# A change to a kernel

A Trainium2 kernel in raw Bass. Each change is traced through the code before it is run; then its result is given, and at the end why.

## The inputs

From the reference program:

~~~python
D_MODEL = 1024
BATCH = 1
SEQ = 512
DEPTH = 1
RWKV_HEAD_DIM = 64
RWKV_HEADS = D_MODEL // (2 * RWKV_HEAD_DIM)
RWKV_WIDTH = RWKV_HEADS * RWKV_HEAD_DIM
DECAY_LORA = 64
ICLR_LORA = 64
GATE_LORA = 128
GN_EPS = 64e-5
N_DIR = 2
DA_HEAD_DIM = 64
DA_HEADS = D_MODEL // (4 * DA_HEAD_DIM)
DA_V_DIM = 2 * DA_HEAD_DIM
DA_QK_WIDTH = DA_HEADS * 2 * DA_HEAD_DIM
DA_V_WIDTH = DA_HEADS * DA_V_DIM
SUBLN_EPS = 1e-5
Q_BLOCK = 128
ROPE_THETA = 500000.0
ROPE_DIM = DA_HEAD_DIM // 4
D_FF = 4 * D_MODEL
PLE_DIM = 256
N_BRANCH = 2
RMS_EPS = 1e-6
RWKV_COLS = 3 * RWKV_WIDTH + N_DIR * DECAY_LORA + N_DIR * ICLR_LORA + GATE_LORA
DA_COLS = 2 * DA_QK_WIDTH + DA_V_WIDTH
GATE_COLS = N_BRANCH * D_MODEL
IN_COLS = RWKV_COLS + DA_COLS + GATE_COLS
CTX_LEN = 256
GRID_W = 64
RET_HEADS = 4
RET_DK = 128
RET_DV = 128
RET_CHUNK = 128
RET_W = RET_HEADS * RET_DV
RET_SCALE = RET_DK ** -0.5
ATT_HEADS = 8
ATT_KV_HEADS = 2
ATT_GROUP = ATT_HEADS // ATT_KV_HEADS
ATT_HD = 64
EPS = 1e-6
def setup_inputs(seed=0):
    out = dict(first_inputs(seed))
    for name, value in second_inputs(seed + 1).items():
        if name != "x":
            out[name + "_2"] = value
    return out
def setup_inputs(seed=0):
    import zlib
    import numpy as np
    out = dict(_drawn_inputs(seed))
    spreads = {}
    factors = {'rwkv_w2': 8.0,
     'rwkv_a2': 7.043,
     'rwkv_k_k': 4.258,
     'rwkv_k_a': 3.56,
     'rwkv_ln_w': 4.355,
     'rwkv_ln_b': 8.0,
     'da_lk1': 5.232,
     'da_lq2': 5.833,
     'da_lk2': 8.0,
     'da_subln_w': 2.758,
     'norm_ple': 8.0,
     'c_ctx_2': 3.975,
     'norm1_g_2': 8.0,
     'norm2_g_2': 22.745,
     'ret_gn_g_2': 8.0,
     'q_norm_g_2': 8.0,
     'k_norm_g_2': 8.0,
     'final_norm_g_2': 7.596}
    for name, (base, spread) in spreads.items():
        noise = np.random.default_rng([zlib.crc32(name.encode()), seed]).standard_normal(out[name].shape)
        drawn = base * np.exp(spread * noise) if base else spread * noise
        out[name] = jnp.asarray(drawn.astype(out[name].dtype))
    for name, factor in factors.items():
        out[name] = (out[name] * factor).astype(out[name].dtype)
    return out
~~~

## The kernel

This version passes the check below. Parts that the changes do not touch are left out, as marked.

~~~python
from contextlib import ExitStack
import numpy as np
import concourse.bass as bass
from concourse import mybir
F32 = mybir.dt.float32
F32R = mybir.dt.float32r
ALU = mybir.AluOpType
ACT = mybir.ActivationFunctionType
AX_X = mybir.AxisListType.X
P = 128
D = 1024
T = 512
TC = 256
KT = D // P
TB = T // P
RW = 512
RT = RW // P
# ... lines 18 to 31 left out
KEYS = TC + T
# ... lines 33 to 70 left out
    before = [lambda row, col: row < col, lambda row, col: row > col]
# ... lines 72 to 126 left out
MOD_PARTS = 6
# ... lines 128 to 133 left out
class Program:
    def __init__(self, nc, ctx, dram):
        self.nc, self.ctx, self.dram = nc, ctx, dram
        self.pair = [ctx.enter_context(nc.psum_tensor(f"pair{i}", [P, 1024], F32)) for i in range(4)]
        self.bank = [self.pair[i // 2][:, 512 * (i % 2):512 * (i % 2) + 512] for i in range(8)]
# ... lines 139 to 154 left out
    def sem(self, name):
        return self.ctx.enter_context(self.nc.semaphore(name))
# ... lines 157 to 165 left out
    def room(self, start, end):
        at = [self.room_start + 1024 * start]
# ... lines 168 to 218 left out
    def dve(self, dve, n, bank, done):
        pass
# ... lines 221 to 226 left out
def gemm_block(pr, hi, lo, stages, first_ahead=(), pe_after=nothing, act_after=nothing, dve_after=nothing, sp_after=nothing,
# ... lines 228 to 230 left out
    pr.plan([stage.jobs[n] for stage, n in order])
    first, first_tile, tiles, end = pr.first_job, pr.first_tile, pr.taken - pr.first_tile, pr.taken
    behind()
    batches, at = [], 0
# ... lines 235 to 337 left out
        self.pr, self.Q, self.out_hi, self.out_lo = pr, Q, out_hi, out_lo
# ... lines 339 to 358 left out
        return self.pr.bank[7 if i in (1, 3) else 6]
# ... lines 360 to 365 left out
        pr, nc, s, Q = self.pr, self.pr.nc, self.s, self.Q
# ... lines 367 to 427 left out
        pr, nc, s = self.pr, self.pr.nc, self.s
# ... lines 429 to 470 left out
    def dve(self, dve, slot):
        pr, nc, s, Q, small = self.pr, self.pr.nc, self.s, self.Q, self.small
        lam, u = self.lam, self.unit(slot)
        if slot == 0:
            lp = pr.param("lam")
            for m in range(2):
                nc.vector.tensor_tensor(lam[:, m:m + 1], lp(2 * m), lp(2 * m + 1), ALU.mult).then_inc(s["lam_in"], 1)
        if slot == 4:
            dve.wait_ge(s["lam_exp"], 1)
            nc.vector.tensor_tensor(lam[:, 4:5], lam[:, 3:4], lam[:, 2:3], ALU.subtract).then_inc(s["lam_made"], 1)
            dve.wait_ge(s["lam_made"], 1)
            nc.vector.tensor_scalar_add(lam[:, 5:6], lam[:, 4:5], -LAMBDA_INIT).then_inc(s["lam_made"], 1)
            dve.wait_ge(s["lam_made"], 2)
        if u is not None:
            dve.wait_ge(s["score"], u + 1)
            for m in range(2):
                nc.vector.tensor_reduce(small[:, u % 2, m:m + 1], pr.bank[4 + m], AX_X, ALU.max, negate=True).then_inc(s["negmax"], 1)
        for i in self.turned_in(slot):
            q = Q[:, DA_ORDER[i], :]
            if i == 0:
                dve.wait_ge(s["table_in"], 16)
            dve.wait_ge(s["rot_done"], i + 1)
            nc.vector.tensor_tensor(self.turned[:, i % 2, :], self.turn_bank(i), self.table[:, 1, :], ALU.mult).then_inc(s["sin_made"], 1)
            nc.vector.tensor_tensor(q, q, self.table[:, 0, :], ALU.mult).then_inc(s["cos_made"], 1)
            dve.wait_ge(s["sin_made"], i + 1)
            dve.wait_ge(s["cos_made"], i + 1)
            nc.vector.tensor_tensor(q, q, self.turned[:, i % 2, :], ALU.add).then_inc(s["roped"], 1)
    def dve_late(self, dve, slot):
        pr, nc, s = self.pr, self.pr.nc, self.s
# ... lines 500 to 525 left out
        self.pr, self.jobs, self.Q, self.beside, self.norm, self.x_in, self.consts_in, self.rstd = (
            pr, jobs, Q, beside, norm, x_in, consts_in, rstd)
# ... lines 528 to 557 left out
    def dve(self, dve, n, bank, done):
        for k in self.SPLIT.get(n, ()):
            dve.wait_ge(self.x_in[k // 2], 16)
            self.norm.dve(dve, k)
        for k in self.SQUARED.get(n, ()):
            if 1 <= k < KT - 1:
                self.norm.dve_add(dve, k)
        self.beside.dve(dve, n)
        self.beside.dve_late(dve, n)
        if n == 2:
            self.norm.rstd_ready(dve)
            for m in range(2):
                self.out(dve, m, self.pr.bank[m], done - 2 + m)
        if n >= 2:
            self.out(dve, n, bank, done)
# ... lines 573 to 578 left out
        self.pr, self.jobs, self.U, self.pad, self.beside, self.spill, self.rstd = pr, jobs, U, pad, beside, spill, rstd
        self.gates, self.activations = gates, activations
        self.scaled, self.own, self.added, self.zeroed = (pr.opening("shift_" + k) for k in ("scaled", "own", "added", "zeroed"))
# ... lines 582 to 586 left out
        pr, nc = self.pr, self.pr.nc
# ... lines 588 to 597 left out
        pr, nc, pad, t = self.pr, self.pr.nc, self.pad, RWKV_ORDER[n]
# ... lines 599 to 603 left out
    def dve(self, dve, n, bank, done):
        if n == 0:
            for j in range(2):
                self.pr.nc.vector.memset(self.pad[:, j, 0:1], 0.0).then_inc(self.zeroed, 1)
                self.pr.nc.vector.memset(self.pad[:, j, T + 1:T + 2], 0.0).then_inc(self.zeroed, 1)
            dve.wait_ge(self.zeroed, 4)
        self.beside.dve(dve, 12 + n)
        if n:
            self.add(dve, n - 1)
        self.beside.dve_late(dve, 12 + n)
        dve.wait_ge(self.pr.job_done, done)
        if n >= 2:
            dve.wait_ge(self.added, 2 * (n - 1))
        self.pr.nc.vector.tensor_tensor(self.pad[:, n % 2, 1:T + 1], bank, self.rstd, ALU.mult).then_inc(self.scaled, 1)
        if n == len(self.jobs) - 3:
            self.gates.low(dve, 0)
        if n == len(self.jobs) - 1:
            self.add(dve, n)
# ... lines 622 to 624 left out
    def __init__(self, pr, x, x_hi=None, x_lo=None, gain=None):
        self.pr, self.x, self.gain, self.x_hi, self.x_lo = pr, x, gain, x_hi, x_lo
        self.use, self.split = pr.sum_uses, pr.sum_splits
# ... lines 628 to 636 left out
        pr, nc, u = self.pr, self.pr.nc, self.use
# ... lines 638 to 642 left out
    def dve(self, dve, k):
        if self.gain is not None:
            dve.wait_ge(self.pr.sum_hi, KT * self.split + k + 1)
            self.pr.nc.vector.scalar_tensor_tensor(self.x_lo[:, k, :], self.x[:, k, :], self.gain(k),
                                                   self.x_hi[:, k, :].bitcast(F32), ALU.mult, ALU.subtract)\
                .then_inc(self.pr.sum_lo, 1)
    def dve_add(self, dve, k):
        pr = self.pr
# ... lines 651 to 656 left out
        pr, nc, u = self.pr, self.pr.nc, self.use
# ... lines 658 to 669 left out
        pr, nc, u = self.pr, self.pr.nc, self.use
# ... lines 671 to 675 left out
        pr, nc, u = self.pr, self.pr.nc, self.use
# ... lines 677 to 679 left out
        pr, nc, u = self.pr, self.pr.nc, self.use
        act.wait_ge(pr.sum_done, u + 1)
        nc.scalar.activation(rstd, pr.bank[7], ACT.Ln, scale=1.0 / D, bias=pr.eps(0)).then_inc(pr.sum_log, 1)
    def finish_exp(self, act, rstd):
        pr, nc, u = self.pr, self.pr.nc, self.use
# ... lines 685 to 696 left out
        self.pr, self.x, self.rstd, self.out_gain, self.first = pr, x, rstd, out_gain, first
# ... lines 698 to 700 left out
        self.squared, self.added, self.summed, self.log, self.made = (
            lambda n: (pr.sum_squared, KT * u + n), lambda n: (pr.sum_added, (KT - 2) * u + n), lambda n: (pr.sum_done, u + n),
            lambda n: (pr.sum_log, u + n), lambda n: (pr.sum_rstd, u + n))
# ... lines 704 to 711 left out
        pr, nc = self.pr, self.pr.nc
# ... lines 713 to 725 left out
        pr, nc, cols = self.pr, self.pr.nc, self.cols(half)
# ... lines 727 to 731 left out
        pr, nc = self.pr, self.pr.nc
# ... lines 733 to 741 left out
        pr, nc, cols = self.pr, self.pr.nc, self.cols(half)
# ... lines 743 to 747 left out
    def dve(self, dve, i):
        for k in self.SCALES.get(self.steps[i], ()):
            self.scale(dve, k, 0)
# ... lines 751 to 763 left out
        pr, nc, u = self.pr, self.pr.nc, self.use
# ... lines 765 to 773 left out
    def dve(self, dve, k):
        pr, nc = self.pr, self.pr.nc
        if k == 0:
            for i in range(2):
                dve.wait_ge(self.shift_hi, i + 1)
                nc.vector.tensor_tensor(self.x_lo[:, :, 0, TC + i], self.shift, self.x_hi[:, :, 0, TC + i].bitcast(F32), ALU.subtract)\
                    .then_inc(self.shift_lo, 1)
        dve.wait_ge(pr.sum_hi, KT * self.split + k + 1)
        x, hi, lo = self.parts(k)
        nc.vector.scalar_tensor_tensor(lo, x, self.gain(k), hi.bitcast(F32), ALU.mult, ALU.subtract).then_inc(pr.sum_lo, 1)
def split_parts(x_hi, x_lo, n):
# ... lines 785 to 793 stand in the diff
        self.hi_made, self.lo_made, self.out, self.stored = (pr.sem("gate_" + k) for k in ("hi", "lo", "out", "stored"))
        self.back = [pr.sem(f"gate_back{i}") for i in range(2)]
        self.tiles, self.point_of, taken = [], {}, 0
        for point, n in enumerate(self.STEPS):
# ... lines 798 to 801 left out
            taken = end
        assert len(self.point_of) == self.JOBS
# ... lines 804 to 811 stand in the diff
    def weight(self, j):
        return self.pr.raw[:, (self.first + j) % RAW_SLOTS, :]
# ... lines 814 to 816 left out
        pr, nc = self.pr, self.pr.nc
        for at in self.tiles[point]:
# ... lines 819 to 832 left out
        pr = self.pr
# ... lines 834 to 841 left out
        pr = self.pr
# ... lines 843 to 845 left out
    def dve(self, dve, point):
        pr = self.pr
        for j in range(self.JOBS):
            if self.point_of[j] + 1 == point:
                dve.wait_ge(pr.job_done, pr.last_job[self.first + j])
                if j:
                    dve.wait_ge(self.stored, 16 * j)
                pr.nc.vector.tensor_tensor(self.staged, pr.bank[3], self.rstd, ALU.mult).then_inc(self.out, 1)
            if self.low_point(j) == point and j + 2 < self.JOBS:
                self.low(dve, j + 2)
# ... lines 856 to 865 left out
def rwkv_block(pr, U, w_lora, room, spare, gates, back, room_free, earlier):
    nc, c = pr.nc, pr.c
    with ExitStack() as ctx:
# ... lines 869 to 873 left out
        level = masks[:, 256:640].rearrange("p (l t) -> p l t", l=6)
# ... lines 875 to 877 left out
        for d in range(2):
# ... lines 879 to 881 left out
            E, R, X = td("e", [P, 8, 64]), td("right", [P, 8, P]), td("x", [P, 8, 64])
            fixed = dict(
                cum=room[:, 4 * d, :], sg=room[:, 4 * d + 1, :], aa=room[:, 4 * d + 2, :], pinv=room[:, 4 * d + 3, :],
                Lc=td("lc", [P, 8, 64]), X=X, E=E, Y=td("y", [P, 8, 64]), Y64=X, R=R,
                M=R[:, :, 0:64], A1=td("ma1", [P, 8, 64]), A2=td("ma2", [P, 8, 64]),
                Phi=R[:, :, 0:64], Z=E, BhN=td("bhn", [P, TB, P]), KhN=td("khn", [P, TB, P]))
# ... lines 888 to 890 left out
        both = lambda p: [(d, dirs[d][p % 2]) for d in range(2)]
        flat = lambda x: x.rearrange("p q t -> p (q t)")
# ... lines 893 to 908 left out
        def gram_part(d, part):
            return pr.pair[3 - d][:, :].rearrange("p (h b a t) -> p h b a t", h=2, b=TB, a=2)[:, :, :, part, :]
        def by_token(which, d):
            return which[:, d, :].unsqueeze(1).unsqueeze(1).to_broadcast([P, 2, TB, 64])
        def by_head(x):
            return x.rearrange("p (h b) t -> p h b t", h=2)
        ORDER = [list(range(NCH)), list(range(NCH))[::-1]]
# ... lines 916 to 921 stand in the diff
            def _(sp):
# ... lines 923 to 925 left out
                sp.wait_ge(s["exps"], 4 * RT)
                sp.wait_ge(s["bk"], 2 * RT)
                sp.wait_ge(s["scaled"], 8 * RT)
                sp.wait_ge(s["ksum"], RT)
# ... lines 930 to 935 left out
            def _(pe):
# ... lines 937 to 958 left out
                def prepare(p, slot):
                    if slot == 2:
                        pe.wait_ge(s["trout"], 6 * p)
# ... lines 962 to 972 left out
                def transposes(p, i):
# ... lines 974 to 978 left out
                    if i == 2:
                        pe.wait_ge(s["vout"], p + 1)
                        if p:
                            pe.wait_ge(s["bout"], p)
                    if i >= 3:
                        pe.wait_ge(s["trout"], 6 * p + i - 2)
# ... lines 985 to 988 left out
                def gram(p, d, left):
                    a = dirs[d][p % 2]
                    for b in range(TB):
                        for cc in range(2):
                            cols = slice((2 * b + cc) * CH, (2 * b + cc + 1) * CH)
                            for hh in range(2):
                                at = 512 * hh + P * b
# ... lines 996 to 1000 left out
                                else:
                                    last = nc.tensor.matmul(pr.pair[3 - d][rows64(cc), at:at + P].rearrange("p (a t) -> p a t", a=2),
                                                            a[left][rows64(hh), cols], a["RK"][rows64(hh), :, cols], start=True, stop=True)
                    last.then_inc(s["gram"], 1)
                def gram_l(p, d):
# ... lines 1006 to 1012 stand in the diff
                    pe.wait_ge(s["m"], 2 * p + 2)
                    pe.wait_ge(s["a2"], 2 * p + 2)
                    for hh, b in heads:
                        q = hh * TB + b
                        for d, a in both(p):
# ... lines 1018 to 1022 left out
                def beside(p, slot):
# ... lines 1024 to 1030 left out
                    if slot == 7:
                        pe.wait_ge(s["vout"], min(p + 2, RT))
# ... lines 1033 to 1038 left out
                for d in range(2):
                    gram_l(0, d)
                    gates.pe(pe, 17 + d)
                gates.pe(pe, 19)
                for p, point in enumerate(pair_points):
                    if p:
                        pe.wait_ge(s["yo"], 2 * p)
# ... lines 1046 to 1088 stand in the diff
                    beside(p, 9)
                    gates.pe(pe, point + 9)
                    vN = v_tokens[:, p % 2]
                    pe.wait_ge(s["mvout"], 2 * p + 2)
                    pe.wait_ge(s["trout"], 6 * (p + 1))
# ... lines 1094 to 1102 left out
                    for d, a in both(p):
                        pe.wait_ge(s["nout"], 2 * p + d + 1)
                        out = pr.pair[2 - 2 * d]
                        for b, hh in in_turn:
                            q, h = hh * TB + b, rows64(hh)
                            for cc in range(2):
                                at = 512 * cc + 64 * b
                                nc.tensor.matmul(out[h, at:at + 64], a["N"][rows64(cc), q, 64:128], a["BhN"][rows64(cc), b, h],
                                                 start=True, stop=True)
                        for b in range(TB):
                            for part in range(2):
                                for hh in range(2):
                                    q, h = hh * TB + b, rows64(hh)
                                    for cc in range(2):
                                        at, r = 512 * cc + 256 + 64 * b, rows64(cc)
                                        left, right = ((a["KhN"][r, b, h], vN[r, b, h]), (a["BhN"][r, b, h], a["N"][r, q, 0:64]))[part]
# ... lines 1119 to 1121 left out
                    for d, a in both(p):
                        for b, hh in in_turn:
                            for cc in range(2):
                                at = 512 * cc + 256 * d + 64 * b
# ... lines 1126 to 1130 left out
                    for i in range(NCH - 1):
                        for d, a in both(p):
                            at = ORDER[d][i]
                            if i == 0:
                                pe.wait_ge(s["phiout"], 2 * p + d + 1)
                                pe.wait_ge(s["zero"], 2 * p + d + 1)
# ... lines 1137 to 1146 stand in the diff
                            for cc in range(2):
                                r = rows64(cc)
                                left, right = ((vN[r, b, h], a["A2"]), (a["N"][r, q, 0:64], a["A1"]))[k]
                                last = nc.tensor.matmul(pr.bank[1 - cc][h, 64 * b:64 * b + 64], left, right[r, q, :],
                                                        start=(b == 0 and d == 0 and k == 0), stop=False, skip_group_check=True)
                        if i == 6:
                            last.then_inc(s["fixed"], 1)
                        gates.pe(pe, point + 13 + i)
# ... lines 1155 to 1164 stand in the diff
                    for b in range(TB):
                        for cc in range(2):
                            for d, a in both(p):
                                for hh in range(2):
                                    last = nc.tensor.matmul(pr.bank[1 - cc][rows64(hh), 64 * b:64 * b + 64],
                                                            a["Z"][rows64(hh), 2 * b + cc, :],
# ... lines 1171 to 1175 left out
            def _(act):
# ... lines 1177 to 1206 left out
                def exps(p, d):
                    a = dirs[d][p % 2]
                    act.wait_ge(s["cum"], 2 * p + d + 1)
                    if p >= 2:
                        act.wait_ge(s["zout"], 14 * (p - 1))
# ... lines 1212 to 1246 left out
                def transposed(p, i):
# ... lines 1248 to 1255 left out
                    if i == 3:
                        nc.scalar.copy(dst[64:128], src[0:64])
                        nc.scalar.copy(dst[0:64], src[64:128]).then_inc(s["trout"], 1)
                    else:
                        nc.scalar.copy(dst, src).then_inc(s["trout"], 1)
# ... lines 1261 to 1273 left out
                for p, point in enumerate(pair_points):
                    for lev in range(1, 5):
# ... lines 1276 to 1278 left out
                        for d, a in both(p):
                            act.wait_ge(s["px"], 2 * u + d + 1)
                            nc.scalar.copy(flat(a["X"][:, :, :]), pr.bank[d]).then_inc(s["xout"], 1)
# ... lines 1282 to 1285 left out
                    for d, a in both(p):
                        act.wait_ge(s["y5"], 2 * p + d + 1)
                        nc.scalar.copy(flat(a["Y64"][:, :, :]), pr.bank[d]).then_inc(s["y64"], 1)
                    gates.act(act, point + 9)
                    for d, a in both(p):
                        act.wait_ge(s["n"], 2 * p + d + 1)
                        act.wait_ge(s["gram"], 4 * (p + 1))
                        nc.scalar.mul(a["N"], pr.pair[2 + d][:, :].rearrange("p (q t) -> p q t", q=8), -1.0).then_inc(s["nout"], 1)
# ... lines 1294 to 1306 left out
            def _(dve):
# ... lines 1308 to 1372 left out
                def bonus(p):
                    dve.wait_ge(s["bsum"], p + 1)
                    nc.vector.tensor_tensor(U[:, 4 + p, :], pr.bank[2], U[:, 8 + p, :], ALU.mult).then_inc(s["bout"], 1)
                def masked(p, d):
                    a = dirs[d][p % 2]
                    dve.wait_ge(s["gram"], 4 * p + d + 1)
                    nc.vector.tensor_tensor(by_head(a["Lc"][:, :, :]), gram_part(d, 1), by_token(strict, d), ALU.mult).then_inc(s["li"], 1)
                def added(p, d):
                    a = dirs[d][p % 2]
                    dve.wait_ge(s["li"], 4 * p + 2 * d + 1)
                    nc.vector.tensor_tensor(a["Lc"][:, :, :], a["Lc"][:, :, :], wide(c["ident64"]), ALU.add).then_inc(s["li"], 1)
# ... lines 1384 to 1392 stand in the diff
                    nc.vector.tensor_tensor(by_head(a["M"]), gram_part(d, 1), by_token(strict, d), ALU.mult).then_inc(s["m"], 1)
                    nc.vector.tensor_tensor(by_head(a["A2"][:, :, :]), gram_part(d, 0), by_token(incl, d), ALU.mult).then_inc(s["a2"], 1)
                def beside(p, lev):
                    more = p + 1 < RT
                    if lev == 1:
                        for d, a in both(p):
# ... lines 1399 to 1425 left out
                for d in range(2):
                    masked(0, d)
                    added(0, d)
                    first_factors(0, d)
# ... lines 1430 to 1441 stand in the diff
                            for d, a in both(p):
                                dve.wait_ge(s["xout"], 2 * (4 * p + lev - 1) + d + 1)
                                if d == 0:
                                    nc.vector.transpose(flat(a["Y"][:, :, :]), flat(a["X"][:, :, :])).then_inc(s["yt"], 1)
                                else:
                                    nc.vector.transpose(flat(a["Y"][0:64, :, :]), flat(a["X"][64:128, :, :]))
                                    nc.vector.transpose(flat(a["Y"][64:128, :, :]), flat(a["X"][0:64, :, :])).then_inc(s["yt"], 1)
                            gates.dve(dve, point + 2 * lev - 1)
                    gates.dve(dve, point + 10)
                    for d, a in both(p):
                        dve.wait_ge(s["pp"], 2 * p + d + 1)
                        nc.vector.memset(a["Z"][:, ORDER[d][0], :], 0.0).then_inc(s["zero"], 1)
                        halves = pr.pair[2 - 2 * d][:, :].rearrange("p (cc x) -> p cc x", cc=2)
                        nc.vector.tensor_tensor(a["Phi"][:, :, :].rearrange("p (cc b) t -> p cc b t", cc=2),
                                                halves[:, :, 0:256].rearrange("p cc (b t) -> p cc b t", b=TB),
                                                c["ident64"].unsqueeze(1).unsqueeze(1).to_broadcast([P, 2, TB, 64]), ALU.add)\
# ... lines 1458 to 1468 left out
                    for i in range(NCH - 1):
                        for d, a in both(p):
                            at, nxt = ORDER[d][i], ORDER[d][i + 1]
# ... lines 1472 to 1478 stand in the diff
                        if p + 1 < RT:
                            if i == 1:
# ... lines 1481 to 1490 stand in the diff
                            for d, a in both(p):
# ... lines 1492 to 1501 stand in the diff
        self.pr, self.A, self.B, self.out_hi, self.out_lo = pr, A, B, out_hi, out_lo
# ... lines 1503 to 1535 left out
        pr, nc, c, s = self.pr, self.pr.nc, self.pr.c, self.s
# ... lines 1537 to 1562 left out
        pr, nc, s = self.pr, self.pr.nc, self.s
# ... lines 1564 to 1578 left out
    def dve(self, dve, h, point):
        pr, nc, s = self.pr, self.pr.nc, self.s
        if (h, point) == (0, 1):
            nc.vector.tensor_scalar(self.qgain[:, :], pr.param("q_norm")(0), ATT_SCALE, None, ALU.mult).then_inc(s["qgain"], 1)
        for n in self.normed_in.get((h, point), ()):
            x = self.items[n][0]
            dve.wait_ge(s["rstd"], n + 1)
            if n == 2:
                dve.wait_ge(s["qgain"], 1)
            nc.vector.scalar_tensor_tensor(x, x, self.qgain[:, :] if n >= 2 else pr.param("k_norm")(0),
                                           self.sq[n][:, :], ALU.mult, ALU.mult).then_inc(s["normed"], 1)
        if point == 0:
            self.dve_turned(dve, self.turned_in.get((h, point), ()))
            self.dve_added(dve, self.turned_in.get((h, point), ()))
# ... lines 1593 to 1604 left out
    def pe_steps(self, pe, steps, last_head, result_out):
        pr, nc, c, s = self.pr, self.pr.nc, self.pr.c, self.s
        N = len(self.steps)
        for n in steps:
# ... lines 1609 to 1640 left out
            if 1 <= n <= N:
                m = n - 1
                for g in range(2):
# ... lines 1644 to 1649 left out
                    for k in range(KEY_T):
                        at = KEYS * g + k * P
                        last = nc.tensor.transpose(pr.bank[4 + at // 512][:, at % 512:at % 512 + P], self.prob[:, m % 2, g, k * P:(k + 1) * P], c["ident"])
                    last.then_inc(s["tr"], 1)
    def act_steps(self, act, last_head, cast):
        pr, nc, c, s = self.pr, self.pr.nc, self.pr.c, self.s
        N = len(self.steps)
# ... lines 1657 to 1679 left out
    def dve_steps(self, dve, last_head, low):
        pr, nc, c, s = self.pr, self.pr.nc, self.pr.c, self.s
        N = len(self.steps)
# ... lines 1683 to 1716 left out
class Decays:
    RATES, WEIGHTS = 24, 30
    def __init__(self, pr, room):
        self.pr = pr
# ... lines 1721 to 1752 left out
    def dve(self, dve, n):
        nc, sm = self.pr.nc, self.sm
        if n == self.RATES:
            dve.wait_ge(self.rate, 1)
            nc.vector.tensor_scalar(sm[:, 1, :], sm[:, 0, :], -1.0, 1.0, ALU.mult, ALU.add).then_inc(self.lg, 1)
            dve.wait_ge(self.lg, 1)
            nc.vector.scalar_tensor_tensor(sm[:, 3, :], sm[:, 1, :], -1.0, sm[:, 0, :], ALU.add, ALU.add).then_inc(self.lg, 1)
            nc.vector.reciprocal(sm[:, 4, :], sm[:, 1, :]).then_inc(self.lg, 1)
            dve.wait_ge(self.lg, 3)
            nc.vector.tensor_tensor(sm[:, 3, :], sm[:, 3, :], sm[:, 4, :], ALU.mult).then_inc(self.lg, 1)
            dve.wait_ge(self.lg, 4)
            dve.wait_ge(self.rate, 2)
            nc.vector.tensor_tensor(sm[:, 5, :], sm[:, 2, :], sm[:, 3, :], ALU.subtract).then_inc(self.lg, 1)
        if n == self.WEIGHTS:
            self.common(dve, 0)
    def common(self, dve, h):
        nc, both = self.pr.nc, self.strip[:, h % 2, 384:512]
        dve.wait_ge(self.exp, 2 * h + 2)
        nc.vector.tensor_tensor(both, both, self.strip[:, h % 2, 896:1024], ALU.mult).then_inc(self.made, 1)
        dve.wait_ge(self.made, 2 * h + 1)
        nc.vector.tensor_tensor(both, both, self.pr.c["ident"], ALU.add).then_inc(self.made, 1)
def second_attention(pr, V, W, A, B, a_hi, a_lo, o, sq, decays, low, high, room, spare):
# ... lines 1775 to 1777 left out
    if True:
# ... lines 1779 to 1784 left out
        S = t("scores", [P, 2, TB, T])
# ... lines 1786 to 1789 left out
        s = pr.stage_sems_kept("rt_", ("rot", "sin", "cos", "roped", "tr", "trout", "kcd", "state", "stateout", "e2", "dq", "score", "sout", "o", "oout", "mean", "centred", "sq", "var", "log", "rstd",
              "silu", "y", "hi", "lo"))
        grouped = GroupedAttention(pr, A, B, a_hi[:, 4:8, :], a_lo[:, 4:8, :], room, spare)
        if True:
# ... lines 1794 to 1940 left out
            def dve_work(dve, low):
# ... lines 1942 to 1985 left out
                for h in range(H):
# ... lines 1987 to 1990 left out
                    for i in range(TB):
# ... lines 1992 to 1995 left out
                        at = 384 - P * i
# ... lines 1997 to 2025 left out
        self.pr, self.U, self.u_gate, self.g2, self.rstd, self.y_hi, self.y_lo = pr, U, u_gate, g2, rstd, y_hi, y_lo
# ... lines 2027 to 2032 left out
        pr, nc, U = self.pr, self.pr.nc, self.U
# ... lines 2034 to 2053 left out
        pr, nc, U = self.pr, self.pr.nc, self.U
# ... lines 2055 to 2069 left out
    def dve(self, dve, n):
        pr, nc, U = self.pr, self.pr.nc, self.U
        if n == 0:
            for p in range(RT):
                dve.wait_ge(self.mean, p + 1)
                nc.vector.tensor_tensor(U[:, p, :], U[:, p, :], pr.bank[4 + p], ALU.subtract).then_inc(self.centred, 1)
        if 3 <= n < 3 + RT:
            p = n - 3
            y = U[:, p, :]
            dve.wait_ge(self.rstd_made, p + 1)
            nc.vector.scalar_tensor_tensor(y, y, pr.param("ln_w")(p), self.rstd[:, p, :], ALU.mult, ALU.mult).then_inc(self.y, 1)
            dve.wait_ge(self.y, 3 * p + 1)
            nc.vector.scalar_tensor_tensor(y, U[:, 4 + p, :], pr.param("ln_b")(p), y, ALU.add, ALU.add).then_inc(self.y, 1)
            dve.wait_ge(self.y, 3 * p + 2)
            dve.wait_ge(self.g, p + 1)
            nc.vector.tensor_tensor(y, y, pr.bank[4 + p], ALU.mult).then_inc(self.y, 1)
        if n >= 4:
            p = n - 4
            dve.wait_ge(self.hi, p + 1)
            nc.vector.tensor_tensor(self.y_lo[:, p, :], U[:, p, :], self.y_hi[:, p, :].bitcast(F32), ALU.subtract).then_inc(self.lo, 1)
class MergeDa(Stage):
    def __init__(self, pr, jobs, G, gates, o_back, beside, load):
        self.pr, self.jobs, self.G, self.gates, self.o_back, self.beside, self.load = pr, jobs, G, gates, o_back, beside, load
# ... lines 2093 to 2107 left out
    def dve(self, dve, n, bank, done):
        self.beside.dve(dve, n)
        dve.wait_ge(self.pr.job_done, done)
        dve.wait_ge(self.sigmoid, n + 1)
        self.pr.nc.vector.tensor_tensor(self.G[:, 8 + n, :], bank, self.G[:, 8 + n, :], ALU.mult).then_inc(self.scaled, 1)
# ... lines 2113 to 2118 left out
        self.pr, self.jobs, self.G, self.da, self.m_hi, self.m_lo = pr, jobs, G, da, m_hi, m_lo
# ... lines 2120 to 2136 left out
    def dve(self, dve, n, bank, done):
        nc, G = self.pr.nc, self.G
        if n == 0:
            dve.wait_ge(self.da.scaled, 8)
        dve.wait_ge(self.pr.job_done, done)
        dve.wait_ge(self.da.sigmoid, 8 + n + 1)
        nc.vector.tensor_tensor(G[:, n, :], bank, G[:, n, :], ALU.mult).then_inc(self.scaled, 1)
        dve.wait_ge(self.scaled, n + 1)
        nc.vector.tensor_tensor(G[:, 8 + n, :], G[:, 8 + n, :], G[:, n, :], ALU.add).then_inc(self.summed, 1)
        if n:
            self.low(dve, n - 1)
        if n == KT - 1:
            self.low(dve, n)
# ... lines 2150 to 2152 left out
    def __init__(self, pr, name, x, moving, norm, gate=None, x_in=None, ready_sem=None):
        self.pr, self.x, self.norm, self.gate, self.x_in, self.ready_sem = pr, x, norm, gate, x_in, ready_sem
        self.jobs = [Job(pr.taken + n, moving) for n in range(KT)]
        self.added = pr.sem(name + "_out")
# ... lines 2157 to 2166 left out
    def dve(self, dve, n, bank, done):
        nc, x = self.pr.nc, self.x
        if n == 0 and self.x_in is not None:
            dve.wait_ge(self.x_in, 16)
        dve.wait_ge(self.pr.job_done, done)
        if self.gate is None:
            nc.vector.tensor_tensor(x[:, n, :], x[:, n, :], bank, ALU.add).then_inc(self.added, 1)
        else:
            nc.vector.scalar_tensor_tensor(x[:, n, :], bank, self.gate(n), x[:, n, :], ALU.mult, ALU.add).then_inc(self.added, 1)
        self.norm.dve(dve, n)
# ... lines 2177 to 2192 left out
class Modulation:
    def __init__(self, pr, cc, spread, room):
        self.pr, self.cc, self.spread = pr, cc, spread
# ... lines 2196 to 2201 left out
        self.added, self.transposed, self.summed, self.reduced, self.made = (
            pr.sem("mod_" + k) for k in ("added", "transposed", "summed", "reduced", "made"))
# ... lines 2204 to 2238 left out
    def reduce(self, pe, combo):
# ... lines 2240 to 2242 left out
        at = MOD_PARTS * KT * row + KT * part
# ... lines 2244 to 2249 left out
        pr, nc = self.pr, self.pr.nc
# ... lines 2251 to 2269 left out
    def __init__(self, pr, name, x, moving, f_hi, f_lo, relu, sq, norm, gate=None, modulation=None, mod_from=None, of=None, beside=None):
        self.beside, self.early = beside, nothing
        self.pr, self.x, self.f_hi, self.f_lo, self.relu, self.sq = pr, x, f_hi, f_lo, relu, sq
        self.norm, self.gate, self.modulation, self.mod_from, self.of = norm, gate, modulation, mod_from, of
        self.relu_made, self.sq_made, self.hi, self.lo, self.added = (pr.sem(f"{name}_{k}") for k in ("relu", "sq", "hi", "lo", "added"))
# ... lines 2275 to 2387 left out
        self.pr, self.x, self.sq, self.rstd, self.hi, self.lo = pr, x, sq, rstd, hi, lo
        (self.landed, self.squared, self.added, self.summed, self.log, self.rstd_made, self.y_made, self.hi_made, self.lo_made) = (
            pr.sem("ctx_" + k) for k in ("in", "sq", "acc", "sum", "log", "rstd", "y", "hi", "lo"))
# ... lines 2391 to 2398 left out
    def dve(self, dve):
        dve.wait_ge(self.squared, 2)
        for i, half in enumerate((4, 2, 1)):
            if i:
                dve.wait_ge(self.added, i)
            self.pr.nc.vector.tensor_tensor(self.sq[:, 0:half, :], self.sq[:, 0:half, :], self.sq[:, half:2 * half, :], ALU.add)\
                .then_inc(self.added, 1)
# ... lines 2406 to 2429 left out
        self.pr, self.x, self.of, self.modulation, self.context = pr, x, of, modulation, context
        self.p_raw, self.p_hi, self.p_lo, self.sig, self.acc2 = p_raw, p_hi, p_lo, sig, acc2
        self.jobs = [Job(pr.taken + n, moving if n % 2 == 0 else split_parts(p_hi, p_lo, 2)) for n in range(2 * KT)]
        (self.p_in, self.p_hi_made, self.p_lo_made, self.gate, self.sigmoid, self.mul, self.added, self.sq, self.acc2_made) = (
            pr.sem("ple_" + k) for k in ("in", "hi", "lo", "gate", "sig", "mul", "add", "sq", "acc2"))
# ... lines 2435 to 2513 left out
class SecondIn(Stage):
    FIRST = 3
    SQUARES, FACTOR = 6, 15
    def __init__(self, pr, x, ple, context, y, a_hi, a_lo, factor, dests, ctx_dests, tiles, scales, decays):
# ... lines 2518 to 2520 left out
        both = [n for n in tiles if n in ctx_dests][:self.FIRST]
# ... lines 2522 to 2936 left out
~~~

## The check

Each version is built for the chip and then run in the instruction-level simulator with its race detector on. The run must end, and the outputs must be finite and agree with the reference within bounds. A version can fail by a data race, a semaphore race, a deadlock, NaN or inf, wrong values, a read of memory that it has not written, or a refusal by the build. The simulator fills memory that was never written with NaN and refuses most reads of bytes that still belong to an earlier tile.

## Change 1, to the kernel above

~~~diff
--- before.py
+++ after.py
@@ -785,9 +785,9 @@
     return [(x_hi[:, k, :], x_lo[:, k, :]) for k in range(n)]
 class Gates:
     JOBS = 16
-    STEPS = [4, 4, 0] + [2, 3, 3, 0] * 2 + [1, 0, 1, 0, 1, 0, 1, 1, 3]
-    STEPS = STEPS + (RT - 1) * [0, 1, 0, 1, 1, 1, 1, 1, 2, 2, 2, 2, 2, 0, 2, 0, 2, 0, 2, 0, 2]
-    STEPS = STEPS + [0, 1, 1, 2, 2, 2, 0, 2, 2, 2, 1, 1, 0, 0, 2, 0, 2, 0, 2, 2, 0]
+    STEPS = [4, 4, 0] + [2, 3, 3, 0] * 2 + [0, 0, 1, 0, 1, 0, 1, 1, 4]
+    STEPS = STEPS + (RT - 1) * [2, 1, 0, 1, 1, 1, 1, 1, 2, 2, 2, 1, 1, 0, 2, 0, 2, 0, 2, 0, 2]
+    STEPS = STEPS + [2, 1, 1, 1, 1, 1, 0, 1, 2, 2, 2, 1, 1, 0, 2, 0, 2, 0, 2, 2, 0]
     PAIR = 21
     def __init__(self, pr, first, parts, rstd, w_hi, staged, spill):
         self.pr, self.first, self.parts, self.rstd, self.w_hi, self.staged, self.spill = pr, first, parts, rstd, w_hi, staged, spill
@@ -804,8 +804,8 @@
         self.start_of_pairs = len(self.STEPS) - RT * self.PAIR
     def low_point(self, j):
         at, pair = self.point_of[j] + 3, self.point_of[j] + 3 - self.start_of_pairs
-        if pair >= 0 and pair % self.PAIR == 2:
-            return at + (2 if pair // self.PAIR == RT - 1 else 4)
+        if pair >= 0:
+            return at + {2: 4, 10: 1}.get(pair % self.PAIR, 0)
         return at
     def plan(self):
         self.pr.plan([Job(self.first + n, self.parts) for n in range(self.JOBS)])
@@ -916,6 +916,8 @@
         heads = [(hh, b) for hh in range(2) for b in range(TB)]
         in_turn = [(b, hh) for b in range(TB) for hh in range(2)]
         rows64 = lambda h: slice(64 * h, 64 * h + 64)
+        def step_bank(d, i):
+            return pr.bank[4 + d][:, 64 * i:64 * i + 64] if i < 4 else pr.bank[2][:, 256 * d + 64 * (i - 4):256 * d + 64 * (i - 3)]
         wide = lambda x: x.unsqueeze(1).to_broadcast([P, 8, 64])
         with nc.Block() as block:
             @block.sync
@@ -1006,7 +1008,7 @@
                     if d == 0:
                         pe.wait_ge(s["trout"], 6 * p + 5)
                     elif p:
-                        pe.wait_ge(s["zout"], 14 * p)
+                        pe.wait_ge(s["zout"], 14 * p - 4)
                     gram(p, d, "Bh")
                 def times_v(p):
                     pe.wait_ge(s["vout"], p + 1)
@@ -1046,43 +1048,29 @@
                     for lev in range(1, 6):
                         u = 5 * p + lev - 1
                         if lev == 1:
-                            for d, a in both(p):
-                                pe.wait_ge(s["x0"], 2 * p + d + 1)
-                                for q in range(8):
-                                    for r in range(2):
-                                        last = nc.tensor.matmul(pr.bank[d][rows64(r), q * 64:(q + 1) * 64], a["Lc"][rows64(r), q, :],
-                                                                a["X"][rows64(r), q, :], start=True, stop=True)
-                                last.then_inc(s["m1"], 1)
+                            pe.wait_ge(s["x0"], 2 * p + 2)
                         else:
                             pe.wait_ge(s["xout"], 2 * (4 * p + lev - 1))
-                            for q in range(8):
-                                for d, a in both(p):
-                                    for r in range(2):
-                                        last = nc.tensor.matmul(pr.bank[d][rows64(r ^ d), q * 64:(q + 1) * 64], a["Lc"][rows64(r), q, :],
-                                                                a["X"][rows64(r), q, :], start=True, stop=True)
-                                    if q == 7:
-                                        last.then_inc(s["m1"], 1)
+                        for q in range(8):
+                            for d, a in both(p):
+                                for r in range(2):
+                                    last = nc.tensor.matmul(pr.bank[d][rows64(r ^ d), q * 64:(q + 1) * 64], a["Lc"][rows64(r), q, :],
+                                                            a["X"][rows64(r), q, :], start=True, stop=True)
+                                if q == 7:
+                                    last.then_inc(s["m1"], 1)
                         beside(p, 2 * lev - 2)
                         gates.pe(pe, point + 2 * lev - 2)
-                        if lev == 1:
+                        pe.wait_ge(s["eout"], 2 * u + 2)
+                        if lev > 1:
+                            pe.wait_ge(s["yt"], 2 * (4 * p + lev - 1))
+                        for q in range(8):
                             for d, a in both(p):
-                                pe.wait_ge(s["eout"], 2 * u + d + 1)
-                                for q in range(8):
-                                    for r in range(2):
-                                        last = nc.tensor.matmul(pr.bank[d][rows64(r), q * 64:(q + 1) * 64], a["Y"][rows64(r), q, :],
-                                                                a["E"][rows64(r), q, :], start=True, stop=True)
-                                last.then_inc(s["px"], 1)
-                        else:
-                            pe.wait_ge(s["eout"], 2 * u + 2)
-                            pe.wait_ge(s["yt"], 2 * (4 * p + lev - 1))
-                            for q in range(8):
-                                for d, a in both(p):
-                                    left, right = (a["Y"], a["E"]) if lev < 5 else (a["E"], a["Y"])
-                                    for r in range(2):
-                                        last = nc.tensor.matmul(pr.bank[d][rows64(r ^ d), q * 64:(q + 1) * 64], left[rows64(r), q, :],
-                                                                right[rows64(r), q, :], start=True, stop=True)
-                                    if q == 7:
-                                        last.then_inc(s["px"] if lev < 5 else s["y5"], 1)
+                                left, right = (a["Y"], a["E"]) if lev < 5 else (a["E"], a["Y"])
+                                for r in range(2):
+                                    last = nc.tensor.matmul(pr.bank[d][rows64(r ^ d), q * 64:(q + 1) * 64], left[rows64(r), q, :],
+                                                            right[rows64(r), q, :], start=True, stop=True)
+                                if q == 7:
+                                    last.then_inc(s["px"] if lev < 5 else s["y5"], 1)
                         if lev < 5:
                             beside(p, 2 * lev - 1)
                             gates.pe(pe, point + 2 * lev - 1)
@@ -1137,10 +1125,12 @@
                                 pe.wait_ge(s["psiout"], 4 * p + 2 * d + 2)
                             else:
                                 pe.wait_ge(s["zout"], 14 * p + 2 * (i - 1) + d + 1)
+                            if i == 4 and d == 0:
+                                pe.wait_ge(s["trout"], min(6 * (p + 2), 6 * RT))
+                                pe.wait_ge(s["bout"], p + 1)
                             for hh in range(2):
-                                last = nc.tensor.matmul(pr.bank[4 + d][rows64(hh), (i % 4) * 64:(i % 4 + 1) * 64],
-                                                        a["Phi"][rows64(hh), 4 * (at % 2) + at // 2, :], a["Z"][rows64(hh), at, :],
-                                                        start=True, stop=True)
+                                last = nc.tensor.matmul(step_bank(d, i)[rows64(hh), :], a["Phi"][rows64(hh), 4 * (at % 2) + at // 2, :],
+                                                        a["Z"][rows64(hh), at, :], start=True, stop=True)
                             last.then_inc(s["step"], 1)
                         for b, hh, d, a, k in fixed_parts[5 * i:5 * (i + 1)]:
                             q, h = hh * TB + b, rows64(hh)
@@ -1155,10 +1145,8 @@
                         if i in (1, 2, 3) and p + 1 < RT:
                             transposes(p + 1, 2 * i - 2)
                             transposes(p + 1, 2 * i - 1)
-                        if i == 4 and p + 1 < RT:
-                            gram_l(p + 1, 0)
-                    if p + 1 < RT:
-                        gram_l(p + 1, 1)
+                        if i in (4, 5) and p + 1 < RT:
+                            gram_l(p + 1, i - 4)
                     pe.wait_ge(s["rbout"], 2 * p + 2)
                     pe.wait_ge(s["zout"], 14 * p + 14)
                     pe.wait_ge(s["fixed"], p + 1)
@@ -1384,9 +1372,17 @@
                 def first_factors(p, d):
                     a = dirs[d][p % 2]
                     dve.wait_ge(s["li"], 4 * p + 2 * d + 2)
-                    nc.vector.tensor_tensor(a["Y"][:, :, :], a["Lc"][:, :, :], wide(level[:, 0, :]), ALU.mult).then_inc(s["y0"], 1)
-                    dve.wait_ge(s["y0"], 2 * p + d + 1)
-                    nc.vector.transpose(flat(a["X"][:, :, :]), flat(a["Y"][:, :, :])).then_inc(s["x0"], 1)
+                    if d == 0:
+                        nc.vector.tensor_tensor(a["Y"][:, :, :], a["Lc"][:, :, :], wide(level[:, 0, :]), ALU.mult).then_inc(s["y0"], 1)
+                        dve.wait_ge(s["y0"], 2 * p + 1)
+                        nc.vector.transpose(flat(a["X"][:, :, :]), flat(a["Y"][:, :, :])).then_inc(s["x0"], 1)
+                    else:
+                        first = level[:, 0, :].unsqueeze(1).to_broadcast([P, 8, 64])
+                        nc.vector.tensor_tensor(a["Y"][0:64, :, :], a["Lc"][64:128, :, :], first[64:128], ALU.mult)
+                        nc.vector.tensor_tensor(a["Y"][64:128, :, :], a["Lc"][0:64, :, :], first[0:64], ALU.mult).then_inc(s["y0"], 1)
+                        dve.wait_ge(s["y0"], 2 * p + 2)
+                        nc.vector.transpose(flat(a["X"][0:64, :, :]), flat(a["Y"][64:128, :, :]))
+                        nc.vector.transpose(flat(a["X"][64:128, :, :]), flat(a["Y"][0:64, :, :])).then_inc(s["x0"], 1)
                 def by_kh(p, d):
                     a = dirs[d][p % 2]
                     dve.wait_ge(s["gram"], 4 * p + d + 3)
@@ -1430,12 +1426,16 @@
                 for p, point in enumerate(pair_points):
                     for lev in range(1, 6):
                         u = 5 * p + lev - 1
+                        if lev in (1, 5):
+                            gates.dve(dve, point + 2 * lev - 2)
                         for d, a in both(p):
                             dve.wait_ge(s["m1"], 2 * u + d + 1)
                             nc.vector.tensor_tensor(a["E"][:, :, :], pr.bank[d].rearrange("p (q t) -> p q t", q=8),
                                                     wide(level[:, lev, :]), ALU.mult).then_inc(s["eout"], 1)
-                        gates.dve(dve, point + 2 * lev - 2)
-                        if lev == 5:
+                        if lev < 5:
+                            if lev > 1:
+                                gates.dve(dve, point + 2 * lev - 2)
+                        else:
                             gates.dve(dve, point + 9)
                         beside(p, lev)
                         if lev < 5:
@@ -1472,7 +1472,7 @@
                             dve.wait_ge(s["step"], 14 * p + 2 * i + d + 1)
                             if i == 0:
                                 dve.wait_ge(s["psiout"], 4 * p + 2 * d + 2)
-                            nc.vector.scalar_tensor_tensor(a["Z"][:, nxt, :], pr.bank[4 + d][:, (i % 4) * 64:(i % 4 + 1) * 64],
+                            nc.vector.scalar_tensor_tensor(a["Z"][:, nxt, :], step_bank(d, i),
                                                            a["pin"][:, at, CH * (1 - d):CH * (1 - d) + 1], a["Z"][:, nxt, :],
                                                            ALU.mult, ALU.add).then_inc(s["zout"], 1)
                         gates.dve(dve, point + 13 + i)
@@ -1481,10 +1481,13 @@
                                 key_sum(p + 1)
                             elif i == 4:
                                 masked(p + 1, 0)
+                                added(p + 1, 0)
                             elif i == 5:
-                                added(p + 1, 0)
+                                first_factors(p + 1, 0)
+                                masked(p + 1, 1)
+                                added(p + 1, 1)
                             elif i == 6:
-                                first_factors(p + 1, 0)
+                                first_factors(p + 1, 1)
                         if i == 0:
                             dve.wait_ge(s["rb"], 2 * p + 2)
                             order = "p (b cc t) -> p cc b t"
@@ -1492,10 +1495,6 @@
                                 nc.vector.tensor_tensor(a["Rb"].rearrange(order, b=TB, cc=2), a["Rt"].rearrange(order, b=TB, cc=2),
                                                         heads_of(pr.pair[3], 256 * d), ALU.add).then_inc(s["rbout"], 1)
                     gates.dve(dve, point + 20)
-                    if p + 1 < RT:
-                        masked(p + 1, 1)
-                        added(p + 1, 1)
-                        first_factors(p + 1, 1)
         pr.release({**s, **earlier})
 class GroupedAttention:
     def __init__(self, pr, A, B, out_hi, out_lo, room, spare):
~~~

### Trace

1. Hunks in order.
- `STEPS`, `low_point`: gate tiles move between points; `low` is delayed by 4 at pair point 2, by 1 at pair point 10.
- `step_bank(d, i)`: steps 0-3 in `bank[4 + d]`, steps 4-6 in `bank[2]` at column `256 * d + 64 * (i - 4)`.
- `gram_l`: d=1 waits `zout >= 14p - 4`.
- PE levels: level 1 takes the interleaved form, output rows `r ^ d`, waits `x0 >= 2p + 2`, `eout >= 2u + 2`.
- PE steps: waits on `trout`, `bout` at i=4; output to `step_bank`; `gram_l(p+1, 1)` moves to i=5.
- `first_factors`: d=1 writes `Y` with halves swapped.
- DVE levels: `gates.dve` at level 1 and 5 moves ahead of the `E` products.
- DVE steps: reads `step_bank`; `masked`, `added`, `first_factors` move earlier; the tail block goes.

2. `STEPS` sums. Old: prefix 8 + 16 + 8 = 32, pair 25, last 23, total 32 + 75 + 23 = 130. With `JOBS = 16` and `KT = 8` parts, 128 would be expected; a recount follows. Old pair: 0+1+0+1+1+1+1+1 = 6, five 2s = 16, then 0,2,0,2,0,2,0,2 = 24. Old last: 0,1,1,2,2,2,0,2,2,2,1,1 = 16, then 0,0,2,0,2,0,2,2,0 = 24. Total 32 + 72 + 24 = 128. New: prefix tail 0,0,1,0,1,0,1,1,4 = 8; pair 2,1,0,1,1,1,1,1 = 8, 2,2,2,1,1 = 16, then 8 = 24; last 2,1,1,1,1,1,0,1 = 8, 2,2,2,1,1 = 16, 0,2,0,2,0,2,0... the printed tail is 0,2,0,2,0,2,2,0 = 8, total 24. Lengths stay 20 + 4·21. Total 128 holds. Jobs end at pair points 7, 12, 20 (last pair 7, 12, 19); before, 8, 12, 20. `low_point`: 7+3 = 10 becomes 11; 15 stays; 23 is next pair point 2, becomes 6 (for the last pair formerly 4). The job that `low(j+2)` serves in the last pair starts at point 8, after 6. The waits inside `Gates.pe` and `low` are left out.

3. Does `step_bank` stay in bounds? i=6, d=1: columns 384:448 of 512. Both directions now land in `bank[2]` for i = 4, 5, 6, where formerly each direction had its own bank.

4. Who touches `bank[2]` at i=4, p=0? PE: d=0 waits `zout >= 7`, `trout >= 12`, `bout >= 1`, writes columns 0:64, `step` becomes 9. d=1 waits `zout >= 14p + 2(i-1) + d + 1 = 8`, writes columns 256:320 on all 128 partitions. DVE: d=0 waits `step >= 9`, reads `bank[2][:, 0:64]` on all 128 partitions, and its increment makes `zout` 9. The PE write for d=1 needs only 8, so nothing orders it against the DVE read of d=0. The read is released by the completion of the d=0 matmuls, which the d=1 matmuls directly follow. The Trainium skill, page "PSUM — Partial Sum Buffer", states that two engines on one bank and quadrant collide even at disjoint columns, and that PSUM is to be guarded by bank, not address. This is an unordered TensorE write against a VectorE read in one bank.

5. Does it recur? i=5, d=0: PE waits `zout >= 9`, writes columns 64:128, while the DVE read of (4, d=1) at 256:320 yields `zout` 10; unordered again. i=5, d=1 waits 10 against the read that yields 11. i=6 alike, and for p=3 the same with 42 added. In the old code (i, d) waited for the read of (i-1, d), the last reader of its own bank, which is what kept each bank exclusive; the shared bank loses that.

6. PE against PE in that bank. (4,0) uses rows `rows64(hh)` with output quadrants of the same `hh`; (4,1) repeats the row tile on the same partitions. Different row tiles write different quadrants, so this closes. `start=True` clears bits of `bank[2]` only, and each `hh` half of a step is a single matmul.

7. Earlier users of `bank[2]`. `bonus` reads it and increments `bout`; PE waits `bout >= p + 1`. The transposes' banks are left out; the `trout >= 6(p+2)` wait covers all six copies of pair p+1, whose transposes PE issues at i = 1, 2, 3, before the wait. `key_sum` and the writer behind `bsum` are left out.

8. `gram_l(p+1, 1)` at i=5 writes `pair[2]`, banks 4 and 5. It waits `zout >= 14(p+1) - 4 = 14p + 10`. The last reads of banks 4, 5 are i=3, `zout` 14p+7 and 14p+8, so closed. `gram_l(p+1, 0)` writes `pair[3]` at i=4 as before. On DVE, `masked(p+1, 1)` at i=5 waits `gram >= 4(p+1) + 2`; PE issues that gram after step 5, needing `zout` 14p+10, made at i=4. No cycle. `li` counts: masked0 1, added0 2, masked1 3, added1 4, matching `4p + 2d + 1` and `+ 2`. `y0`, `x0` keep d=0 then d=1.

9. `first_factors` overwrites. `X` shares with `Y64`; `Lc`, `X`, `Y` for d=1 are now written at i = 5, 6, after DVE has waited `step`, which PE increments after the level matmuls of pair p. `E` is `Z`, written at level 1 of p+1 after `m1`, which follows the `yo` wait. Closed by those waits as far as printed.

10. Layout for d=1. `Y[0:64]` takes `Lc[64:128]` times `first[64:128]`: both inputs start at partition 64, as the compiler check on start partitions asks; the output quadrant differs. The first product has no increment, the second carries `y0`, as in the existing paired transposes. `X[0:64]` is the transpose of `Y[64:128]`, from `Lc[0:64]`, so `X` is unswapped like `Lc`. m1 writes rows `r ^ 1`, so `E` is swapped, matching `Y`; px swaps back, so `X` is unswapped, and level 2 transposes `Y[0:64]` from `X[64:128]`. Consistent, provided `level` repeats in both halves, which levels 2-5 already require.

11. Level 1 PE: row tile r writes `bank[d]` rows `r ^ d`; row tile 0 goes to bank 0 rows 0:64 and bank 1 rows 64:128, so no quadrant of a bank gets two row tiles. `m1` for d=0 fires at q=7 before the d=1 writes to bank 1, a different bank from the one DVE reads first. The `gates.dve` moves depend on left-out waits.

12. Weighing. The build finds nothing illegal in the printed operands. No deadlock shows in the printed waits; the gate reschedule rests on unseen lines and sits partly earlier in the program. The missing order in steps 4 and 5 holds on every schedule, first at p=0, i=4. The accesses are to disjoint columns, so the forecast rests on the detector counting by bank. The forecast is a PSUM bank conflict in `bank[2]`.

Verdict before the run: it fails with a data race (chance of passing: 30 in 100).

### Result

The version failed with a data race.

~~~text
PsumBankConflict: PSUM bank conflict (core 0): DVE READ(pair1) and the earlier PE WRITE(pair1) both use PSUM bank 2, partitions 0-31, and nothing orders them: the earlier instruction is PE instruction #1669 and engine DVE is only synchronized with PE instructions through #1668.
Prior Instruction I-2990 :  PE Matmult wait:S[rw_zout]>=8 out=[dt.float32@pair1_set+256:[[1024, 64], [1, 64]]] in=[dt.float32@rw_e1_set+192:[[512, 64], [1, 64]], dt.float32@rw_right1_set+640:[[1024, 64], [1, 64]]] start_tensor_calc=True stop_tensor_calc=True tile_size=(64, 64) tile_position=(0, 0) 
Current Instruction I-6289 : DVE TensorScalarPtr wait:S[rw_step]>=9 out=[dt.float32@rw_e0_set+320:[[512, 128], [1, 64]]] in=[dt.float32@pair1_set:[[1024, 128], [1, 64]], dt.float32@rw_pin0_set+324:[[1040, 128], [1, 1]], dt.float32@rw_e0_set+320:[[512, 128], [1, 64]]] op0=AluOpType.mult reverse0=False op1=AluOpType.add reverse1=False apply_transpose=False is_tensor_scalar_addr=False is_scalar_tensor_tensor=True is_tensor_tensor_scan=False negate_second_output=False  update:S[rw_zout]++1
~~~

## Trying a fix

Step 4 found it: I-2990 is the d=1 write at `pair1_set+256`, released by `rw_zout>=8`; I-6289 is the d=0 read of `pair1_set`, released by `rw_step>=9`. Step 5's repeats need mending too: each later `bank[2]` write must await the immediately preceding read.

~~~diff
--- before.py
+++ after.py
@@ -1125,5 +1125,5 @@
                                 pe.wait_ge(s["psiout"], 4 * p + 2 * d + 2)
                             else:
-                                pe.wait_ge(s["zout"], 14 * p + 2 * (i - 1) + d + 1)
+                                pe.wait_ge(s["zout"], 14 * p + 2 * (i - 1) + d + 1 + (1 if 2 * i + d > 8 else 0))
                             if i == 4 and d == 0:
                                 pe.wait_ge(s["trout"], min(6 * (p + 2), 6 * RT))
~~~

From (4, d=1) on, PE waits for `14 * p + 2 * i + d`, so every earlier read of `bank[2]` is complete. DVE reaches (5,0) and (6,0) only after `masked` for d=0 and d=1, whose grams PE has issued by then, so no printed cycle arises. The main risk is a second fault behind the first, in the earlier `first_factors`, the moved gate work or left-out users of `bank[2]`; the printed waits argue for passing. Chance of passing: 77 in 100.

The patched version passed the check.

The run confirms that the added order removes the conflict and that no second fault stood behind it for this check; the patched version was not run on a chip. The patch cures the fault: the wait rises by one from (4, d=1) on, which also covers step 5's repeats, though no run tested those alone. It gives up the overlap of each later `bank[2]` write with the other direction's read just before it. The rest of the change stays.

## Why change 1 failed

The deciding rule comes from the Trainium skill, page "PSUM — Partial Sum Buffer": two engines in one bank and quadrant collide even at disjoint columns. A chip would be harmed whenever the two overlap: that page reports an error status and wrong data for colliding readers. Before the change each direction owned `pr.bank[4 + d]`, so the same `zout` wait covered that bank's previous read, and DVE's concurrent read lay in the other bank.

The trace in hindsight. The forecast was right, and step 4 decided it. Step 2 opens with "pair 25, last 23, total 32 + 75 + 23 = 130"; the lists sum to 24, 24 and 128, as its own recount found. Its "before, 8, 12, 20" holds for the first three pairs only: in the last pair the jobs formerly ended at points 5, 11 and 19. The doubt in step 12 is settled: the detector reports the conflict by bank and partitions, here bank 2 and partitions 0-31, although the columns are disjoint. Of step 5's repeats, the one at (6, d=0) also rests on left-out lines of `gates.pe`, which PE runs just before it; for (5, d=0), (5, d=1) and (6, d=1) the waits are printed. Steps 2, 7, 9 and 11 rested on left-out lines (`Gates` waits, the transposes' banks). The patched version keeps the moved gates, the earlier grams and the layout of steps 10 and 11, and together they pass in the simulator.

To carry over. When a change brings accesses of two engines into one PSUM bank and a shared 32-partition quadrant, at whatever columns, check that each such pair is ordered. Where two interleaved PE-write, DVE-read chains come to share them, each PE write must also be ordered after the other chain's latest read. A wait on its own chain's previous read covered the bank only while the chain owned it.
